# A change to a kernel

A Trainium2 kernel in Tile for eight cores. Each change is traced through the code before it is run; then its result is given, and at the end why.

## The inputs

From the reference program:

~~~python
D_MODEL = 1024
BATCH = 1
SEQ = 256
DEPTH = 2
CHUNK = 64
Q_BLOCK = 128
FOX_HEADS = 4
FOX_HEAD_DIM = 64
SB_HEADS = 4
SB_HEAD_DIM = 64
GDN_HEADS = 4
GDN_KEY_DIM = 128
GDN_VAL_DIM = 128
CONV_WIDTH = 4
FOX_W = FOX_HEADS * FOX_HEAD_DIM
SB_W = SB_HEADS * SB_HEAD_DIM
GDN_KW = GDN_HEADS * GDN_KEY_DIM
GDN_VW = GDN_HEADS * GDN_VAL_DIM
MIX_W = FOX_W + SB_W + GDN_VW
N_BRANCH = 3
FFN_HIDDEN = 2816
N_SUBLAYERS = 3
IN_SIZES = (FOX_W, FOX_W, FOX_W, FOX_HEADS,
            SB_W, SB_W, SB_W,
            2 * GDN_KW + GDN_VW, GDN_HEADS, GDN_HEADS,
            GDN_VW,
            N_BRANCH * D_MODEL)
IN_COLS = sum(IN_SIZES)
DEEPNORM_ALPHA = (2.0 * DEPTH) ** 0.25
DEEPNORM_BETA = (8.0 * DEPTH) ** -0.25
LN_EPS = 1e-5
RMS_EPS = 1e-6
kernel_name = 'hybrid_fox_sb_gdn_macaron_deepnorm'
_drawn_inputs = setup_float32
def setup_float32(seed: int = 0) -> dict:
    key = jax.random.key(0)
    ks = jax.random.split(key, 20)
    f32 = jnp.float32
    def nrm(k, shape, s):
        return jax.random.normal(k, shape, f32) * s
    x = nrm(ks[0], (BATCH, SEQ, D_MODEL), 1.0)
    c = nrm(ks[1], (BATCH, D_MODEL), 1.0)
    w_ada = nrm(ks[2], (DEPTH, D_MODEL, N_SUBLAYERS * 3 * D_MODEL), 0.2 * D_MODEL ** -0.5)
    b_ada = nrm(ks[3], (DEPTH, N_SUBLAYERS * 3 * D_MODEL), 0.02)
    ln_g = 1.0 + nrm(ks[4], (DEPTH, N_SUBLAYERS, D_MODEL), 0.02)
    ln_b = nrm(ks[5], (DEPTH, N_SUBLAYERS, D_MODEL), 0.02)
    ffn_w_up = nrm(ks[6], (DEPTH, 2, D_MODEL, 2 * FFN_HIDDEN), D_MODEL ** -0.5)
    ffn_w_down = nrm(ks[7], (DEPTH, 2, FFN_HIDDEN, D_MODEL), DEEPNORM_BETA * FFN_HIDDEN ** -0.5)
    w_in = nrm(ks[8], (DEPTH, D_MODEL, IN_COLS), D_MODEL ** -0.5)
    b_forget = jax.random.uniform(ks[9], (DEPTH, FOX_HEADS), f32, 1.0, 5.0)
    conv_w = nrm(ks[10], (DEPTH, CONV_WIDTH, 2 * GDN_KW + GDN_VW), CONV_WIDTH ** -0.5)
    gdn_a_log = jnp.log(jax.random.uniform(ks[11], (DEPTH, GDN_HEADS), f32, 1.0, 16.0))
    dt = jnp.exp(jax.random.uniform(ks[12], (DEPTH, GDN_HEADS), f32, math.log(1e-3), math.log(1e-1)))
    gdn_dt_bias = dt + jnp.log(-jnp.expm1(-dt))
    gdn_norm_g = 1.0 + nrm(ks[13], (DEPTH, GDN_VAL_DIM), 0.02)
    w_branch = jnp.concatenate([nrm(ks[14], (DEPTH, FOX_W, D_MODEL), FOX_W ** -0.5),
                                nrm(ks[15], (DEPTH, SB_W, D_MODEL), SB_W ** -0.5),
                                nrm(ks[16], (DEPTH, GDN_VW, D_MODEL), GDN_VW ** -0.5)], axis=1)
    w_o = nrm(ks[17], (DEPTH, D_MODEL, D_MODEL), DEEPNORM_BETA * D_MODEL ** -0.5)
    return {'x': x, 'c': c, 'w_ada': w_ada, 'b_ada': b_ada, 'ln_g': ln_g, 'ln_b': ln_b,
            'ffn_w_up': ffn_w_up, 'ffn_w_down': ffn_w_down, 'w_in': w_in, 'b_forget': b_forget,
            'conv_w': conv_w, 'gdn_a_log': gdn_a_log, 'gdn_dt_bias': gdn_dt_bias,
            'gdn_norm_g': gdn_norm_g, 'w_branch': w_branch, 'w_o': w_o}
def setup_float32(seed=0):
    import zlib
    import numpy as np
    out = dict(_drawn_inputs(seed))
    spreads = {}
    factors = {'b_ada': 3.203, 'gdn_norm_g': 8.0}
    for name, (base, spread) in spreads.items():
        noise = np.random.default_rng([zlib.crc32(name.encode()), seed]).standard_normal(out[name].shape)
        drawn = base * np.exp(spread * noise) if base else spread * noise
        out[name] = __import__('jax').numpy.asarray(drawn.astype(out[name].dtype))
    for name, factor in factors.items():
        out[name] = (out[name] * factor).astype(out[name].dtype)
    return out
def setup_inputs():
    return {k: jnp.asarray(v).astype(jnp.bfloat16) for k, v in setup_float32(0).items()}
~~~

## The kernel

This version passes the check below. Parts that the changes do not touch are left out, as marked.

~~~python
import numpy as np
import ml_dtypes
from concourse import mybir
import concourse.bass as bass
BF = mybir.dt.bfloat16
F32 = mybir.dt.float32
AF = mybir.ActivationFunctionType
OP = mybir.AluOpType
AX = mybir.AxisListType
GROUP = [list(range(8))]
ALL8 = ("core_a", "core_b", "hbm")
H4 = ("core_a", "core_b")
# ... lines 13 to 16 left out
HID = 352
GATE_COLS = 3596
# ... lines 19 to 28 left out
def _const_tables():
    i = np.arange(128)[:, None]
    j = np.arange(128)[None, :]
    ident = np.eye(128)
# ... lines 33 to 40 left out
    cb = np.concatenate(cols, axis=1).astype(ml_dtypes.bfloat16)
# ... lines 42 to 44 left out
    am = np.concatenate([fox, sbm], axis=2).astype(ml_dtypes.bfloat16)
# ... lines 46 to 54 left out
def kernel(tc, ins, outs):
    nc = tc.nc
    PE, V, A, P, SP = nc.tensor, nc.vector, nc.scalar, nc.gpsimd, nc.sync
    out = outs[0]
    pid = nc.partition_id()
    head = pid // 2
    half = pid % 2
    cb_np, am_np, sel_np = _const_tables()
    cb_d = nc.inline_tensor(cb_np, name="cbtab")
# ... lines 64 to 70 stand in the diff
        cin = wt.tile([128, 8], BF, name="cin")
        vr = wt.tile([32, 128], BF, name="vr")
        br = wt.tile([72, 2, 128], BF, name="br")
        lnr = wt.tile([96, 128], BF, name="lnr")
        cb = wt.tile([128, 13 * 128], BF, name="cb")
        am = wt.tile([128, 512], BF, name="am")
        selc = wt.tile([128, 16], F32, name="selc")
# ... lines 78 to 122 stand in the diff
            c = wt.tile([128, 4, 128], BF, name=f"wcc{l}")
            o = wt.tile([128, 1024], BF, name=f"wo{l}")
# ... lines 125 to 173 stand in the diff
        lm1 = cb[:, 640:768]
        def lmt(n):
            return cb[:, 768 + 128 * n:896 + 128 * n]
        def two(ap):
            return ap.unsqueeze(1).broadcast_to([128, 2, 128])
        sc = wk.tile([128, 8], BF, name="sc")
        A.activation(out=sc[:], in_=cin[:], func=AF.Silu)
        def to_cols(src, n, name):
            pv = psum((128, 1024), BF)
            PE.transpose(pv[:, 0:n], src, ident[0:n, 0:n])
            t = wk.tile([128, n], F32, name=name)
            V.tensor_copy(t[:], pv[:, 0:n])
            return t
        def own(src, n, name):
            t = wk.tile([128, n], F32, name=name)
            V.tensor_copy(t[:].unsqueeze(2), src[:, 0:8 * n].rearrange("p (a b) -> p a b", b=8)[:, :, bass.ds(pid, 1)])
# ... lines 190 to 249 stand in the diff
            return sca[i + 1][:, 0:1] if i < 5 else ln_g(5)
        def all_gather(out_ap, in_ap, pattern):
            with tc.collective(replica_groups=GROUP, shared_outs=[out_ap], sems=1) as cc:
                (s,) = cc.sems
                inc = cc.remote_dma_broadcast_einops(out_ap, in_ap, remote_sem=s, repeat=pattern)
                cc.wait_inc(s, inc, acquire=[out_ap])
        def all_to_all(out_ap, in_ap):
            with tc.collective(replica_groups=GROUP, shared_outs=[out_ap], sems=1) as cc:
# ... lines 258 to 271 stand in the diff
        for j in range(2):
            for k in range(8):
                PE.matmul(pm0[:, j:j + 1], lhsT=wada_a[:, k, j, :], rhs=sc[:, k:k + 1], start=(j == 0 and k == 0), stop=(j == 1 and k == 7))
        m0 = wk.tile([128, 2], F32, name="m0")
        V.tensor_tensor(out=m0[:], in0=pm0[:, 0:2], in1=bo[:], op=OP.add)
        V.tensor_scalar(out=m0[:, 1:2], in0=m0[:, 1:2], scalar1=1.0, scalar2=None, op0=OP.add)
        px = psum((128, 1024), BF)
        for t in range(2):
            PE.transpose(px[:, 128 * t:128 * t + 128], xs[:, t, :], ident)
        ax = rot.tile([128, 256], F32, name="ax", tag="ax")
        A.mul(out=ax[:], in_=px[:, 0:256], mul=ALPHA)
        zb = rot.tile([128, 256], BF, name="za", tag="za")
# ... lines 284 to 293 stand in the diff
            V.tensor_tensor(out=st[:, 8:10], in0=st[:, 0:2], in1=st[:, 0:2], op=OP.mult)
            V.tensor_tensor(out=st[:, 4:6], in0=st[:, 2:4], in1=st[:, 8:10], op=OP.subtract)
            V.tensor_scalar(out=st[:, 4:6], in0=st[:, 4:6], scalar1=LN_EPS, scalar2=None, op0=OP.max)
            A.activation(out=st[:, 10:12], in_=st[:, 4:6], func=AF.Ln)
            A.activation(out=st[:, 6:8], in_=st[:, 10:12], func=AF.Exp, scale=-0.5)
            if i < 6:
                dg = rot.tile([128, 2, 128], F32, name="dg", tag="dg", bufs=1)
                for t in range(2):
                    V.tensor_scalar(out=dg[:, t, :], in0=identf[:], scalar1=st[:, 6 + t:7 + t], scalar2=None, op0=OP.mult)
                pb = psum()
                PE.matmul(pb[:, 0:256], lhsT=onesf[:], rhs=dg[:].rearrange("p t n -> p (t n)"), start=True, stop=True)
                rb = rot.tile([128, 256], F32, name="rb", tag="rb")
# ... lines 306 to 312 left out
            ms = rot.tile([33, 256], BF, name="ms", tag="ms")
# ... lines 314 to 326 left out
        for q in range(2):
            t = wk.tile([128, 2, 33], BF, name=f"mst{q}")
            P.memset(t[:], 0.0)
            msts.append(t)
        identf = wk.tile([128, 128], F32, name="identf")
# ... lines 332 to 344 stand in the diff
                with tc.collective(replica_groups=GROUP, shared_outs=[rec[:]], sems=1) as cc:
                    inc = cc.remote_dma_broadcast_einops(rec[:], pay[:], remote_sem=cc.sems[0], rearrange="R p S f -> S p R f")
                    cc.wait_inc(cc.sems[0], inc, acquire=[rec[:]])
            else:
                dst = adar[ada_l]
                with tc.collective(replica_groups=GROUP, shared_outs=[rec[:], dst[:]], sems=2) as cc:
                    inc2 = cc.remote_dma_broadcast_einops(dst[:], adap[ada_l][:], remote_sem=cc.sems[1], repeat="R p f -> S p R f")
                    inc = cc.remote_dma_broadcast_einops(rec[:], pay[:], remote_sem=cc.sems[0], rearrange="R p S f -> S p R f")
                    cc.wait_inc(cc.sems[1], inc2, acquire=[dst[:]])
                    cc.wait_inc(cc.sems[0], inc, acquire=[rec[:]])
# ... lines 355 to 363 stand in the diff
            P.tensor_scalar(out=axa[:], in0=ax[:], scalar1=a_next(i), scalar2=None, op0=OP.mult)
            za = rot.tile([128, 256], BF, name="za", tag="za")
            V.scalar_tensor_tensor(out=za[:], in0=ys[:, 0:256], scalar=s2a[:], in1=axa[:], op0=OP.mult, op1=OP.add)
# ... lines 367 to 387 stand in the diff
            t = rot.tile([128, 256], F32, name="axt", tag="axt")
            P.tensor_tensor(out=t[:], in0=z[:], in1=rb[:], op=OP.mult)
            V.tensor_tensor(out=t[:], in0=t[:], in1=nb[:, 0:256], op=OP.add)
            gb = wk.tile([128, 2], F32, name=f"gb{i}")
            P.tensor_scalar(out=gb[:, 0:1], in0=ln_g(i), scalar1=ALPHA, scalar2=None, op0=OP.mult)
            P.tensor_scalar(out=gb[:, 1:2], in0=ln_b(i), scalar1=ALPHA, scalar2=None, op0=OP.mult)
            n = rot.tile([128, 256], F32, name="ax", tag="ax")
            P.tensor_scalar(out=n[:], in0=t[:], scalar1=gb[:, 0:1], scalar2=gb[:, 1:2], op0=OP.mult, op1=OP.add)
# ... lines 396 to 432 stand in the diff
                    PE.matmul(yp[j // 2][:, 256 * (j % 2):256 * (j % 2) + 256], lhsT=wd[0:sz, k, 128 * j:128 * j + 128],
                              rhs=hs[k][0:sz], start=(k == 0 and j % 2 == 0), stop=(k == 2 and j % 2 == 1))
            if norm is not None:
                return yp, st, rb
            return yp
        def mixer_consts(l):
            c = {}
            ea = wk.tile([128, 1], F32, name=f"ea{l}")
            A.activation(out=ea[:], in_=alog_raw[:, l:l + 1], func=AF.Exp)
            sl = wk.tile([128, 6], F32, name=f"sl{l}")
# ... lines 443 to 453 left out
            P.memset(gx[:, :, 0:3], 0.0)
            qz = wk.tile([128, 2, 128], BF, name=f"qz{l}")
            P.memset(qz[:], 0.0)
            vz = wk.tile([128, 2, 2, 128], BF, name=f"vz{l}")
            P.memset(vz[:], 0.0)
            return dict(S=S, dgc=dgc, bs=bs, rows=rows, gx=gx, qz=qz, vz=vz)
        def mixer(l, U, awb, aws, st, ms, rb, c):
            w, ws = win[l], wsc[l]
            S, rows, gx, qz, vz = c["S"], c["rows"], c["gx"], c["qz"], c["vz"]
# ... lines 463 to 478 stand in the diff
            V.tensor_scalar(out=y[:], in0=y[:], scalar1=c["bs"][0:65], scalar2=selc[0:65, 6:7], op0=OP.add, op1=OP.mult)
            sil = []
            for t, col in enumerate((0, 128, 256)):
                ps = proj(col)
                V.tensor_tensor(out=gx[:, t, 3:259], in0=ps[:, 0:256], in1=rb, op=OP.mult)
# ... lines 484 to 539 left out
            V.tensor_tensor(out=v2(X), in0=v2(tmp2), in1=two(ident), op=OP.add)
            V.tensor_tensor(out=v2(tmp), in0=v2(LT), in1=two(lmt(0)), op=OP.mult)
            V.tensor_tensor(out=v2(XT), in0=v2(tmp), in1=two(ident), op=OP.add)
            cts = []
            for n in range(1, 7):
# ... lines 545 to 550 stand in the diff
            pq2 = proj(512)
            hs = bass.ds(half * 128, 128)
            V.scalar_tensor_tensor(out=qz[0:64, 0, :], in0=pq2[0:64, hs], scalar=0.125, in1=rb[0:64, hs], op0=OP.mult, op1=OP.mult)
            V.scalar_tensor_tensor(out=qz[64:128, 1, :], in0=pq2[64:128, hs], scalar=0.125, in1=rb[64:128, hs], op0=OP.mult, op1=OP.mult)
            for t in range(2):
# ... lines 556 to 562 stand in the diff
                pT = psum()
                for t in range(2):
                    s_ = slice(128 * t, 128 * t + 128)
                    PE.matmul(pT[:, s_], lhsT=cts[n][:, s_], rhs=X[:, s_], start=True, stop=True)
                T = rot.tile([128, 256], BF, name="T", tag="T")
                V.tensor_copy(T[:], pT[:, 0:256])
                pXT = psum()
                PE.matmul(pXT[:, 0:256], lhsT=ident, rhs=XT[:], start=True, stop=False)
# ... lines 571 to 677 left out
            c0, c1 = slice(0, 128), slice(128, 256)
# ... lines 679 to 686 left out
            pst = psum()
# ... lines 688 to 700 left out
            A.activation(out=osq[:], in_=po[:, hs], func=AF.Square)
            og = wtile([128, 128], F32, "og")
            V.tensor_tensor(out=og[:], in0=po[:, hs], in1=ge[:, hs], op=OP.mult)
            pms = psum()
            PE.matmul(pms[:, 0:128], lhsT=ones, rhs=osq[:], start=True, stop=True)
            rs = wtile([128, 128], F32, "rs")
            V.scalar_tensor_tensor(out=rs[:], in0=pms[:, 0:128], scalar=1.0 / 128, in1=eq[:], op0=OP.mult, op1=OP.add)
            A.activation(out=rs[:], in_=rs[:], func=AF.Ln)
# ... lines 709 to 715 stand in the diff
                py = psum()
                for hh in range(4):
                    PE.matmul(py[:, 0:256].rearrange("p (b n) -> p b n", b=2), lhsT=wb[:, hh, :], rhs=orec[:, 2 * hh:2 * hh + 2, a, :], start=(hh == 0), stop=(hh == 3))
                ys.append(py)
            ma = wtile([128, 256], F32, "ma")
            mb = wtile([128, 256], F32, "mb")
            V.scalar_tensor_tensor(out=ma[:], in0=gts[0][:], scalar=1.0, in1=ys[0][:, 0:256], op0=OP.add, op1=OP.mult)
            V.scalar_tensor_tensor(out=mb[:], in0=gts[1][:], scalar=1.0, in1=ys[1][:, 0:256], op0=OP.add, op1=OP.mult)
            P.tensor_tensor(out=ma[:], in0=ma[:], in1=mb[:], op=OP.add)
            mc = wtile([128, 256], F32, "mc")
            V.scalar_tensor_tensor(out=mc[:], in0=gts[2][:], scalar=1.0, in1=ys[2][:, 0:256], op0=OP.add, op1=OP.mult)
            mg = wtile([128, 256], BF, "mg")
            V.tensor_tensor(out=mg[:], in0=ma[:], in1=mc[:], op=OP.add)
            yp = [psum() for _ in range(4)]
            for j in range(8):
                PE.matmul(yp[j // 2][:, 256 * (j % 2):256 * (j % 2) + 256], lhsT=wo[l][:, 128 * j:128 * j + 128], rhs=mg[:], start=True, stop=True)
            return yp
        def rows_of(i):
            if i == 6:
# ... lines 735 to 746 stand in the diff
            awb, aws = aw
# ... lines 748 to 763 stand in the diff
            for hh in range(2):
                ps = psum()
                for r in range(4):
                    PE.matmul(ps[:, 128 * r:128 * r + 128], lhsT=U[:, 4 * hh + r, 128 * t:128 * t + 128], rhs=ident, start=(r == 0), stop=False)
                PE.matmul(ps[:], lhsT=ms[:, 128 * t:128 * t + 128], rhs=gbf[0:33, 512 * hh:512 * hh + 512], start=False, stop=True)
                if hh == 0:
                    A.activation(out=ot[:, t, 512 * hh:512 * hh + 512], in_=ps[:], func=AF.Copy, scale=st[:, 6 + t:7 + t])
# ... lines 771 to 773 left out
~~~

## The check

Each version is built for the chip and then run in the instruction-level simulator with its race detector on. The run must end, and the outputs must be finite and agree with the reference within bounds. A version can fail by a data race, a semaphore race, a deadlock, NaN or inf, wrong values, a read of memory that it has not written, or a refusal by the build. The simulator fills memory that was never written with NaN and refuses most reads of bytes that still belong to an earlier tile. Tile gives a tile its slot at its first write; tiles of one tag take their slots in the order in which the code first writes them, while other ready work may be reordered; a deadlock over slots is found when the kernel is built.

## Change 1, to the kernel above

~~~diff
--- before.py
+++ after.py
@@ -64,7 +64,8 @@
     am_d = nc.inline_tensor(am_np, name="amtab")
     sel_d = nc.inline_tensor(sel_np, name="seltab")
     with tc.sbuf_pool(name="wt", bufs=1) as wt, tc.sbuf_pool(name="wk", bufs=1) as wk, \
-         tc.sbuf_pool(name="rot", bufs=2) as rot, tc.psum_pool(name="ps", bufs=8) as psp:
+         tc.sbuf_pool(name="rot", bufs=2) as rot, tc.psum_pool(name="ps", bufs=8) as psp, \
+         tc.manual_schedule(engines={mybir.EngineType.Activation, mybir.EngineType.SP}):
         def psum(shape=(128, 512), dt=F32):
             return psp.tile(list(shape), dt, name="ps", tag="ps")
         xs = wt.tile([128, 2, 128], BF, name="xs")
@@ -78,45 +79,53 @@
         scr = wt.tile([128, 2, 12], BF, name="scr")
         V.memset(vr[:], 0.0)
         SP.dma_start(out=cin[:], in_=ins["c"][0].rearrange("(p k) -> p k", p=128))
-        wada_a = wt.tile([128, 8, 2, 128], BF, name="wada_a")
-        wada = [wt.tile([128, 8, 896 + 256 * l], BF, name=f"wada{l}", tag="wada", bufs=1) for l in range(1)]
+        wada_a = wt.tile([128, 8, 2, 128], BF, name="wada_a", tag="wada1", bufs=1)
+        wada = [wt.tile([128, 8, n], BF, name=f"wada{q}", tag=f"wada{q // 2}", bufs=1) for q, n in enumerate((384, 512, 1152))]
         wsrc = [ins["w_ada"][l].rearrange("(p k) n -> p k n", p=128) for l in range(2)]
         for j in range(2):
             SP.dma_start(out=wada_a[:, :, j, :], in_=wsrc[0][:, :, bass.ds(pid * 128 + 1024 * j, 128)])
         A.dma_start(out=cb[:, 0:128], in_=cb_d[:, 0:128])
         A.dma_start(out=xs[:], in_=ins["x"][0].rearrange("(t p) d -> p t d", p=128))
-        for l in range(2):
-            A.dma_start(out=br[:, l, :], in_=ins["b_ada"][l].rearrange("(j n) -> j n", n=128))
+        A.dma_start(out=br[:, 0, :], in_=ins["b_ada"][0].rearrange("(j n) -> j n", n=128))
         A.dma_start(out=selc[:], in_=sel_d[:, :])
-        A.dma_start(out=lnr[0:48, :], in_=ins["ln_g"].rearrange("l s (j n) -> (l s j) n", n=128))
-        A.dma_start(out=lnr[48:96, :], in_=ins["ln_b"].rearrange("l s (j n) -> (l s j) n", n=128))
         wup, wdn, win, wsc, wfa, wsb, wcc, wo = {}, {}, {}, {}, {}, {}, {}, {}
+        ev = [None]
+        def gate(inst):
+            ev[0] = inst
+        def ld(out, in_):
+            i = SP.dma_start(out=out, in_=in_)
+            if ev[0] is not None:
+                tc.add_manual_dep(i.ins, ev[0].ins.name, mybir.DependencyInfo(mybir.DependencyClass.Sync, mybir.DependencyReason.DATA), reason="load window")
+                ev[0] = None
         def load_up(l, f):
             t = wt.tile([128, 8, 2 * HID], BF, name="wup", tag="wup", bufs=2)
             src = ins["ffn_w_up"][l, f].rearrange("(k p) n -> p k n", p=128)
-            SP.dma_start(out=t[:, :, 0:HID], in_=src[:, :, bass.ds(pid * HID, HID)])
-            SP.dma_start(out=t[:, :, HID:], in_=src[:, :, bass.ds(pid * HID + 8 * HID, HID)])
+            ld(t[:, :, 0:HID], src[:, :, bass.ds(pid * HID, HID)])
+            ld(t[:, :, HID:], src[:, :, bass.ds(pid * HID + 8 * HID, HID)])
             wup[(l, f)] = t
         def load_down(l, f):
             t = wt.tile([128, 3, 1024], BF, name="wdn", tag="wdn", bufs=2)
             src = ins["ffn_w_down"][l, f]
-            SP.dma_start(out=t[:, 0:2, :], in_=src[0:256].rearrange("(k p) n -> p k n", p=128))
-            SP.dma_start(out=t[0:96, 2, :], in_=src[256:352])
+            ld(t[:, 0:2, :], src[0:256].rearrange("(k p) n -> p k n", p=128))
+            ld(t[0:96, 2, :], src[256:352])
             wdn[(l, f)] = t
-        def load_in(l):
-            t = wt.tile([128, 8, 1280], BF, name="win", tag="win", bufs=1)
-            s = wt.tile([128, 8, 65], BF, name="wsc", tag="wsc", bufs=2)
+        def load_in(l, part):
             src = ins["w_in"][l].rearrange("(k p) n -> p k n", p=128)
-            P.memset(s[:], 0.0)
-            for dst, col in ((0, 2052), (128, 1540), (256, 2564)):
-                SP.dma_start(out=t[:, :, dst:dst + 128], in_=src[:, :, bass.ds(head * 128 + col, 128)])
+            if part == 0:
+                t = wt.tile([128, 8, 1280], BF, name="win", tag="win", bufs=1)
+                s = wt.tile([128, 8, 65], BF, name="wsc", tag="wsc", bufs=2)
+                P.memset(s[:], 0.0)
+                win[l], wsc[l] = t, s
+            t = win[l]
+            if part < 2:
+                for dst, col in (((0, 2052), (128, 1540)), ((256, 2564),))[part]:
+                    ld(t[:, :, dst:dst + 128], src[:, :, bass.ds(head * 128 + col, 128)])
+                return
             for dst, col in ((384, 256), (448, 1028), (512, 0), (576, 772), (640, 512), (704, 1284)):
-                SP.dma_start(out=t[:, :, dst:dst + 64], in_=src[:, :, bass.ds(head * 64 + col, 64)])
-            SP.dma_start(out=t[:, :, 768:896], in_=src[:, :, bass.ds(head * 128 + 3084, 128)])
+                ld(t[:, :, dst:dst + 64], src[:, :, bass.ds(head * 64 + col, 64)])
+            ld(t[:, :, 768:896], src[:, :, bass.ds(head * 128 + 3084, 128)])
             for g in range(3):
-                SP.dma_start(out=t[:, :, 896 + 128 * g:1024 + 128 * g],
-                             in_=src[:, :, bass.ds(pid * 128 + GATE_COLS + 1024 * g, 128)])
-            win[l], wsc[l] = t, s
+                ld(t[:, :, 896 + 128 * g:1024 + 128 * g], src[:, :, bass.ds(pid * 128 + GATE_COLS + 1024 * g, 128)])
         def load_out(l):
             a = wt.tile([128, 4, 128], BF, name=f"wfa{l}")
             b = wt.tile([128, 4, 128], BF, name=f"wsb{l}")
@@ -125,49 +134,65 @@
             P.memset(a[64:128], 0.0)
             P.memset(b[0:64], 0.0)
             br = ins["w_branch"][l]
-            SP.dma_start(out=a[0:64], in_=br[0:256].rearrange("(h p) n -> p h n", p=64))
-            SP.dma_start(out=b[64:128], in_=br[256:512].rearrange("(h p) n -> p h n", p=64))
-            SP.dma_start(out=c[:], in_=br[512:1024].rearrange("(h p) n -> p h n", p=128))
-            SP.dma_start(out=o[:], in_=ins["w_o"][l])
+            ld(a[0:64], br[0:256].rearrange("(h p) n -> p h n", p=64))
+            ld(b[64:128], br[256:512].rearrange("(h p) n -> p h n", p=64))
+            ld(c[:], br[512:1024].rearrange("(h p) n -> p h n", p=128))
+            ld(o[:], ins["w_o"][l])
             wfa[l], wsb[l], wcc[l], wo[l] = a, b, c, o
         load_up(0, 0)
-        SP.dma_start(out=cb[:, 128:], in_=cb_d[:, 128:])
-        SP.dma_start(out=selc[:], in_=sel_d[:, :])
-        SP.dma_start(out=am[:], in_=am_d[bass.ds(half, 1)].rearrange("o p k -> (o p) k"))
         gbf = wt.tile([128, 1024], BF, name="gbf")
         bias_raw = wt.tile([128, 2], BF, name="bias_raw")
         alog_raw = wt.tile([128, 2], BF, name="alog_raw")
         P.memset(gbf[:], 0.0)
         P.memset(bias_raw[:], 0.0)
         P.memset(alog_raw[:], 0.0)
-        load_down(0, 0)
-        SP.dma_start(out=wada[0][:], in_=wsrc[0][:, :, bass.ds(pid * 896 + 2048, 896)])
-        for l in range(2):
-            wrow = ins["w_in"][l, bass.ds(pid * 128, 128)]
-            A.dma_start(out=scr[:, l, 0:4], in_=wrow[:, 768:772])
-            A.dma_start(out=scr[:, l, 4:12], in_=wrow[:, 3076:3084])
-        for l in range(2):
-            for t in range(3):
-                SP.dma_start(out=vr[12 * l + 4 * t:12 * l + 4 * t + 4, :],
-                             in_=ins["conv_w"][l][:, bass.ds(head * 128 + 512 * t, 128)])
-        SP.dma_start(out=vr[24:26, :], in_=ins["gdn_norm_g"][:, :])
-        SP.dma_start(out=bias_raw[0:1, :], in_=ins["b_forget"].rearrange("l o -> o l"))
-        SP.dma_start(out=bias_raw[64:65, :], in_=ins["gdn_dt_bias"].rearrange("l o -> o l"))
-        SP.dma_start(out=alog_raw[64:65, :], in_=ins["gdn_a_log"].rearrange("l o -> o l"))
-        load_in(0)
-        load_out(0)
-        load_up(0, 1)
-        wada.append(wt.tile([128, 8, 1152], BF, name="wada1", tag="wada", bufs=1))
-        SP.dma_start(out=wada[1][:], in_=wsrc[1][:, :, bass.ds(pid * 1152, 1152)])
-        load_down(0, 1)
-        load_up(1, 0)
-        load_down(1, 0)
-        load_in(1)
-        load_out(1)
-        load_up(1, 1)
-        load_down(1, 1)
-        SP.dma_start(out=gbf[0:1, :], in_=ins["ln_g"][1, 2:3, :])
-        SP.dma_start(out=gbf[32:33, :], in_=ins["ln_b"][1, 2:3, :])
+        def load_w0():
+            for l in range(2):
+                wrow = ins["w_in"][l, bass.ds(pid * 128, 128)]
+                ld(scr[:, l, 0:4], wrow[:, 768:772])
+                ld(scr[:, l, 4:12], wrow[:, 3076:3084])
+            load_down(0, 0)
+            ld(wada[0][:], wsrc[0][:, :, bass.ds(pid * 384 + 2048, 384)])
+            load_in(0, 0)
+            ld(lnr[0:48, :], ins["ln_g"].rearrange("l s (j n) -> (l s j) n", n=128))
+            ld(lnr[48:96, :], ins["ln_b"].rearrange("l s (j n) -> (l s j) n", n=128))
+            ld(br[:, 1, :], ins["b_ada"][1].rearrange("(j n) -> j n", n=128))
+            for l in range(2):
+                for t in range(3):
+                    ld(vr[12 * l + 4 * t:12 * l + 4 * t + 4, :], ins["conv_w"][l][:, bass.ds(head * 128 + 512 * t, 128)])
+            ld(vr[24:26, :], ins["gdn_norm_g"][:, :])
+            ld(bias_raw[0:1, :], ins["b_forget"].rearrange("l o -> o l"))
+            ld(bias_raw[64:65, :], ins["gdn_dt_bias"].rearrange("l o -> o l"))
+            ld(alog_raw[64:65, :], ins["gdn_a_log"].rearrange("l o -> o l"))
+            ld(cb[:, 128:], cb_d[:, 128:])
+            ld(am[:], am_d[bass.ds(half, 1)].rearrange("o p k -> (o p) k"))
+            ld(gbf[0:1, :], ins["ln_g"][1, 2:3, :])
+            ld(gbf[32:33, :], ins["ln_b"][1, 2:3, :])
+        def loads_after(what, inst):
+            gate(inst)
+            if what == ("U", 0):
+                load_w0()
+            elif what == ("A2A", 0):
+                load_in(0, 1)
+            elif what == ("U", 1):
+                load_in(0, 2)
+                load_out(0)
+                ld(wada[1][:], wsrc[0][:, :, bass.ds(pid * 512 + 5120, 512)])
+                load_up(0, 1)
+                load_down(0, 1)
+                load_up(1, 0)
+            elif what == ("U", 2):
+                ld(wada[2][:], wsrc[1][:, :, bass.ds(pid * 1152, 1152)])
+            elif what == ("U", 3):
+                load_down(1, 0)
+                load_in(1, 0)
+                load_in(1, 1)
+            elif what == ("U", 4):
+                load_in(1, 2)
+                load_out(1)
+                load_up(1, 1)
+                load_down(1, 1)
+            ev[0] = None
         ident = cb[:, 0:128]
         ones = cb[:, 128:256]
         m_l, m_lt, m_it = cb[:, 256:384], cb[:, 384:512], cb[:, 512:640]
@@ -190,60 +215,62 @@
             return t
         bc0 = to_cols(br[:, 0, :], 72, "bc0")
         bo = own(bc0, 2, "bo")
-        lnc, lno = None, None
         def ln_g(i):
             return lno[:, i:i + 1]
         def ln_b(i):
             return lno[:, 6 + i:7 + i]
         sca = {}
         abst = {}
-        payw = [19, 9]
         adap, adar = {}, {}
-        def ada_cols(l):
-            n = 7 + 2 * l
+        AG_ = ((0, 16, 3), (0, 40, 4), (1, 0, 9))
+        modt = [wk.tile([128, 9, 8], F32, name=f"mod{l}") for l in range(2)]
+        def ada_cols(q):
+            l, c0, n = AG_[q]
             ps = psum()
             for j in range(n):
                 for k in range(8):
-                    PE.matmul(ps[:, j:j + 1], lhsT=wada[l][:, k, 128 * j:128 * j + 128], rhs=sc[:, k:k + 1], start=(j == 0 and k == 0), stop=(j == n - 1 and k == 7))
-            t = wk.tile([128, payw[l]], F32, name=f"adap{l}")
+                    PE.matmul(ps[:, j:j + 1], lhsT=wada[q][:, k, 128 * j:128 * j + 128], rhs=sc[:, k:k + 1], start=(j == 0 and k == 0), stop=(j == n - 1 and k == 7))
+            w = n + (12 if q == 0 else 0)
+            t = wk.tile([128, w], F32, name=f"adap{q}")
             V.tensor_copy(t[:, 0:n], ps[:, 0:n])
-            if l == 0:
-                V.tensor_copy(t[:, 7:19].bitcast(BF), scr[:].rearrange("p l n -> p (l n)"))
-            adap[l] = t
-            adar[l] = wk.tile([128, 8, payw[l]], F32, name=f"adar{l}")
-        def ada_use(l):
-            n = 7 + 2 * l
-            mod = wk.tile([128, 9, 8], F32, name=f"mod{l}")
+            if q == 0:
+                P.tensor_copy(t[:, n:].bitcast(BF), scr[:].rearrange("p l n -> p (l n)"))
+            adap[q] = t
+            adar[q] = wk.tile([128, 8, w], F32, name=f"adar{q}")
+        def ada_use(q):
+            l, c0, n = AG_[q]
+            subs = ((1,), (2,), (0, 1, 2))[q]
+            mod = modt[l]
             mf = mod[:].rearrange("p a b -> p (a b)")
-            bc = bc0 if l == 0 else bc1
-            rv = adar[l][:, :, 0:n]
-            V.tensor_tensor(out=mf[:, 72 - 8 * n:].rearrange("p (r j) -> p r j", r=8), in0=rv, in1=bc[:, 72 - 8 * n:72].rearrange("p (r j) -> p r j", r=8), op=OP.add)
-            if l == 0:
-                V.memset(mf[:, 0:16], 0.0)
-            mo = own(mf, 9, f"mo{l}")
-            t = wk.tile([128, 3, 4], F32, name=f"sca{l}")
-            V.tensor_scalar(out=t[:, :, 2], in0=mo[:, 2::3], scalar1=0.5, scalar2=0.5, op0=OP.mult, op1=OP.add)
-            s0 = 1 - l
-            if l == 0:
-                V.memset(t[:, 0, 0:1], 0.0)
-            for s in range(s0, 3):
-                V.scalar_tensor_tensor(out=t[:, s, 0:1], in0=mo[:, 3 * s + 1:3 * s + 2], scalar=1.0, in1=ln_g(3 * l + s - 1), op0=OP.add, op1=OP.mult)
-            for s in range(3):
-                sca[3 * l + s] = t[:, s, :]
-            m1 = wk.tile([128, 3, 8], F32, name=f"m1p{l}")
-            st = wk.tile([128, 3, 8, 33], BF, name=f"abst{l}")
-            P.memset(st[:], 0.0)
-            p0 = 3 * l - 1
-            g = lnc[:, 8 * (p0 + s0):8 * (p0 + 3)].rearrange("p (a b) -> p a b", b=8)
-            b = lnc[:, 48 + 8 * (p0 + s0):48 + 8 * (p0 + 3)].rearrange("p (a b) -> p a b", b=8)
-            P.tensor_scalar(out=m1[:], in0=mod[:, 1::3, :], scalar1=1.0, scalar2=None, op0=OP.add)
-            P.tensor_tensor(out=st[:, s0:3, :, 0], in0=m1[:, s0:3], in1=g, op=OP.mult)
-            P.tensor_tensor(out=m1[:, s0:3], in0=m1[:, s0:3], in1=b, op=OP.mult)
-            P.tensor_tensor(out=st[:, s0:3, :, 32], in0=m1[:, s0:3], in1=mod[:, 3 * s0::3, :], op=OP.add)
-            for s in range(s0, 3):
-                abst[3 * l + s] = st[:, s]
+            bc = bcs[l]
+            sl = slice(c0, c0 + 8 * n)
+            V.tensor_tensor(out=mf[:, sl].rearrange("p (r j) -> p r j", r=8), in0=adar[q][:, :, 0:n], in1=bc[:, sl].rearrange("p (r j) -> p r j", r=8), op=OP.add)
+            w0, nw = c0 // 8, n
+            mo = wk.tile([128, n], F32, name=f"mo{q}")
+            V.tensor_copy(mo[:].unsqueeze(2), mod[:, w0:w0 + n, bass.ds(pid, 1)])
+            for w in range(w0, w0 + n):
+                i = 3 * l + w // 3
+                if i not in sca:
+                    sca[i] = wk.tile([128, 3], F32, name=f"sca{i}")
+                if w % 3 == 1:
+                    V.scalar_tensor_tensor(out=sca[i][:, 0:1], in0=mo[:, w - w0:w - w0 + 1], scalar=1.0, in1=ln_g(i - 1), op0=OP.add, op1=OP.mult)
+                elif w % 3 == 2:
+                    V.tensor_scalar(out=sca[i][:, 2:3], in0=mo[:, w - w0:w - w0 + 1], scalar1=0.5, scalar2=0.5, op0=OP.mult, op1=OP.add)
+            for s in subs:
+                i = 3 * l + s
+                st = absts[i]
+                t = wk.tile([128, 8], F32, name=f"m1p{i}")
+                P.tensor_scalar(out=t[:], in0=mod[:, 3 * s + 1, :], scalar1=1.0, scalar2=None, op0=OP.add)
+                P.tensor_tensor(out=st[:, :, 0], in0=t[:], in1=lnc[:, 8 * i - 8:8 * i], op=OP.mult)
+                P.tensor_tensor(out=t[:], in0=t[:], in1=lnc[:, 40 + 8 * i:48 + 8 * i], op=OP.mult)
+                P.tensor_tensor(out=st[:, :, 32], in0=t[:], in1=mod[:, 3 * s, :], op=OP.add)
+                abst[i] = st
+        absts = {}
+        for i in range(1, 6):
+            absts[i] = wk.tile([128, 8, 33], BF, name=f"abst{i}")
+            P.memset(absts[i][:], 0.0)
         def pick_scalars(l):
-            rec = adar[0][:, :, 7:19].bitcast(BF)
+            rec = adar[0][:, :, 3:15].bitcast(BF)
             for q, row in enumerate((0, 32, 64)):
                 P.tensor_copy(wsc[l][:, :, row:row + 1], rec[:, :, bass.ds(head + 12 * l + 4 * q, 1)])
         def a_next(i):
@@ -258,14 +285,14 @@
                 (s,) = cc.sems
                 inc = cc.remote_dma_broadcast_einops(out_ap, in_ap, remote_sem=s, rearrange="R p S f -> S p R f")
                 cc.wait_inc(s, inc, acquire=[out_ap])
-        def awb_rows(i, w, ncols, name):
+        def awb_rows(i, w, base, ncols, name):
             t = rot.tile([33, ncols], BF, name=name, tag="awb" + str(ncols), bufs=1)
             st = abst[i]
             for c0 in range(0, ncols, 512):
                 n = min(512, ncols - c0)
                 ps = psum()
                 for k in range(8):
-                    PE.matmul(ps[0:33, 0:n], lhsT=st[:, k, :], rhs=w[:, k, c0:c0 + n], start=(k == 0), stop=(k == 7))
+                    PE.matmul(ps[0:33, 0:n], lhsT=st[:, k, :], rhs=w[:, k, base + c0:base + c0 + n], start=(k == 0), stop=(k == 7))
                 A.copy(out=t[:, c0:c0 + n], in_=ps[0:33, 0:n])
             return t
         pm0 = psum()
@@ -284,10 +311,6 @@
         V.tensor_scalar(out=zb[:], in0=px[:, 0:256], scalar1=m0[:, 1:2], scalar2=m0[:, 0:1], op0=OP.mult, op1=OP.add)
         U = rot.tile([128, 8, 256], BF, name="U", tag="U")
         all_gather(U[:], zb[:], "R p f -> S p R f")
-        lnc = to_cols(lnr[:], 96, "lnc")
-        lno = own(lnc, 12, "lno")
-        bc1 = to_cols(br[:, 1, :], 72, "bc1")
-        vc = to_cols(vr[:], 32, "vc")
         def norm_terms(i, strec):
             st = wk.tile([128, 12], F32, name=f"st{i}")
             V.tensor_reduce(out=st[:, 0:4], in_=strec[:].rearrange("p r f -> p f r"), axis=AX.X, op=OP.add)
@@ -332,13 +355,14 @@
         onesf = wk.tile([128, 128], F32, name="onesf")
         P.tensor_copy(identf[:], ident)
         P.memset(onesf[:], 1.0)
-        def finish(i, yparts, ax, ada_l, rows_fn, last_set):
+        stc = wk.tile([128, 2], BF, name="stc")
+        P.memset(stc[:, 0:1], -1.0 / 1024)
+        P.memset(stc[:, 1:2], 1.0 / 1024)
+        def finish(i, yparts, ax, ada_l, rows_fn, _u):
             pay = rot.tile([128, 8, 256], BF, name="pay", tag="pay", bufs=1)
             for q in range(4):
-                if q % 2 == 0:
-                    A.copy(out=pay[:, 2 * q:2 * q + 2, :], in_=yparts[q][:].rearrange("p (a n) -> p a n", a=2))
-                else:
-                    V.tensor_copy(pay[:, 2 * q:2 * q + 2, :], yparts[q][:].rearrange("p (a n) -> p a n", a=2))
+                A.copy(out=pay[:, 2 * q, :], in_=yparts[q][:, 0:256])
+                V.tensor_copy(pay[:, 2 * q + 1, :], yparts[q][:, 256:512])
             A.preload_act_table_set("natural_log_exp_and_others")
             rec = rot.tile([128, 8, 256], BF, name="rec", tag="rec", bufs=1)
             if ada_l is None:
@@ -355,9 +379,11 @@
                 ada_use(ada_l)
                 if ada_l == 0:
                     pick_scalars(0)
+            aw = rows_fn() if ada_l is None or ada_l == 1 else None
             ys = psum()
             for r in range(8):
-                PE.matmul(ys[:, 0:256], lhsT=ident, rhs=rec[:, r, :], start=(r == 0), stop=(r == 7))
+                mm = PE.matmul(ys[:, 0:256], lhsT=ident, rhs=rec[:, r, :], start=(r == 0), stop=(r == 7))
+            loads_after(("A2A", i), mm)
             s2a = wk.tile([128, 1], F32, name=f"s2a{i}")
             V.tensor_tensor(out=s2a[:], in0=sca[i][:, 2:3], in1=a_next(i), op=OP.mult)
             axa = rot.tile([128, 256], F32, name="axa", tag="axa")
@@ -367,21 +393,23 @@
             U = rot.tile([128, 8, 256], BF, name="U", tag="U")
             strec = rot.tile([128, 8, 4], F32, name="strec", tag="strec")
             z = rot.tile([128, 256], F32, name="z", tag="z")
-            z2 = rot.tile([128, 256], F32, name="z2", tag="z2")
+            zb = rot.tile([128, 2, 256], BF, name="zb", tag="zb")
             sp = rot.tile([128, 4], F32, name="stpay", tag="stpay")
+            V.scalar_tensor_tensor(out=zb[:, 0, :], in0=ys[:, 0:256], scalar=sca[i][:, 2:3], in1=ax[:], op0=OP.mult, op1=OP.add)
+            V.tensor_tensor(out=zb[:, 1, :], in0=zb[:, 0, :], in1=zb[:, 0, :], op=OP.mult)
+            pst = psum()
+            for a in range(2):
+                for t in range(2):
+                    PE.matmul(pst[:, 2 * a + t:2 * a + t + 1], lhsT=zb[:, a, 128 * t:128 * t + 128], rhs=stc[:, a:a + 1], start=(a + t == 0), stop=(a + t == 2))
+            V.tensor_tensor(out=sp[:], in0=pst[:, 0:4], in1=selc[:, 10:14], op=OP.add)
             V.scalar_tensor_tensor(out=z[:], in0=ys[:, 0:256], scalar=sca[i][:, 2:3], in1=ax[:], op0=OP.mult, op1=OP.add)
-            A.activation(out=z2[:], in_=z[:], func=AF.Square)
-            pst = psum()
-            for a, src in enumerate((z, z2)):
-                for t in range(2):
-                    PE.matmul(pst[:, 2 * a + t:2 * a + t + 1], lhsT=src[:, 128 * t:128 * t + 128], rhs=selc[:, 8 + a:9 + a], start=(a + t == 0), stop=(a + t == 2))
-            V.tensor_tensor(out=sp[:], in0=pst[:, 0:4], in1=selc[:, 10:14], op=OP.add)
             with tc.collective(replica_groups=GROUP, shared_outs=[U[:], strec[:]], sems=2) as cc:
                 inc = cc.remote_dma_broadcast_einops(U[:], za[:], remote_sem=cc.sems[0], repeat="R p f -> S p R f")
                 inc2 = cc.remote_dma_broadcast_einops(strec[:], sp[:], remote_sem=cc.sems[1], repeat="R p f -> S p R f")
                 cc.wait_inc(cc.sems[0], inc, acquire=[U[:]])
                 cc.wait_inc(cc.sems[1], inc2, acquire=[strec[:]])
-            aw = rows_fn()
+            if aw is None:
+                aw = rows_fn()
             return U, strec, z, aw
         def next_ax(i, z, rb, st):
             nb = mean_bc(st)
@@ -396,37 +424,53 @@
             return n
         TILES = ((0, 128), (128, 128), (256, 96))
         def ffn(l, f, U, awb, norm):
-            w, wd = wup[(l, f)], wdn[(l, f)]
-            pre = []
-            for off, sz in TILES:
+            w = wup[(l, f)]
+            hs = []
+            for n, (off, sz) in enumerate(TILES):
+                pre = []
                 for base in (0, HID):
                     ps = psum()
                     for k in range(8):
-                        PE.matmul(ps[0:sz, 0:256], lhsT=w[:, k, base + off:base + off + sz], rhs=U[:, k, :],
-                                  start=(k == 0), stop=(k == 7 and awb is None))
+                        mm = PE.matmul(ps[0:sz, 0:256], lhsT=w[:, k, base + off:base + off + sz], rhs=U[:, k, :],
+                                       start=(k == 0), stop=(k == 7 and awb is None))
+                        if k == 0 and n == 0 and base == 0:
+                            loads_after(("U", 3 * l + f * 2), mm)
                     pre.append(ps)
-            if norm is not None:
-                st, ms, rb = norm()
-            A.preload_act_table_set("silu_and_others")
-            hs = []
-            for n, (off, sz) in enumerate(TILES):
-                g, u = pre[2 * n:2 * n + 2]
-                if awb is not None:
-                    for ps, base in ((g, 0), (u, HID)):
-                        PE.matmul(ps[0:sz, 0:256], lhsT=awb[:, base + off:base + off + sz], rhs=ms[:], start=False, stop=True)
-                sg = rot.tile([128, 256], BF, name="sg", tag="sg")
-                h = rot.tile([128, 256], BF, name=f"h{off}", tag=f"h{off}")
-                if awb is None:
-                    A.activation(out=sg[0:sz], in_=g[0:sz, 0:256], func=AF.Silu)
-                    V.tensor_tensor(out=h[0:sz], in0=u[0:sz, 0:256], in1=sg[0:sz], op=OP.mult)
+                if n == 0:
+                    P0 = pre
+                    if norm is None:
+                        A.preload_act_table_set("silu_and_others")
+                        todo = ((0, P0),)
+                    else:
+                        todo = ()
+                elif n == 1:
+                    if norm is not None:
+                        st, ms, rb = norm()
+                        A.preload_act_table_set("silu_and_others")
+                        todo = ((0, P0), (1, pre))
+                    else:
+                        todo = ((1, pre),)
                 else:
-                    tg = rot.tile([128, 256], F32, name="tg", tag="tg")
-                    tu = rot.tile([128, 256], BF, name="tu", tag="tu")
-                    V.tensor_tensor(out=tg[0:sz], in0=g[0:sz, 0:256], in1=rb[0:sz], op=OP.mult)
-                    A.activation(out=sg[0:sz], in_=tg[0:sz], func=AF.Silu)
-                    V.tensor_tensor(out=tu[0:sz], in0=u[0:sz, 0:256], in1=rb[0:sz], op=OP.mult)
-                    V.tensor_tensor(out=h[0:sz], in0=tu[0:sz], in1=sg[0:sz], op=OP.mult)
-                hs.append(h)
+                    todo = ((2, pre),)
+                for m, (g, u) in todo:
+                    off_, sz_ = TILES[m]
+                    if awb is not None:
+                        for ps, base in ((g, 0), (u, HID)):
+                            PE.matmul(ps[0:sz_, 0:256], lhsT=awb[:, base + off_:base + off_ + sz_], rhs=ms[:], start=False, stop=True)
+                    sg = rot.tile([128, 256], BF, name="sg", tag="sg")
+                    h = rot.tile([128, 256], BF, name=f"h{off_}", tag=f"h{off_}")
+                    if awb is None:
+                        A.activation(out=sg[0:sz_], in_=g[0:sz_, 0:256], func=AF.Silu)
+                        V.tensor_tensor(out=h[0:sz_], in0=u[0:sz_, 0:256], in1=sg[0:sz_], op=OP.mult)
+                    else:
+                        tg = rot.tile([128, 256], F32, name="tg", tag="tg")
+                        tu = rot.tile([128, 256], BF, name="tu", tag="tu")
+                        V.tensor_tensor(out=tg[0:sz_], in0=g[0:sz_, 0:256], in1=rb[0:sz_], op=OP.mult)
+                        A.activation(out=sg[0:sz_], in_=tg[0:sz_], func=AF.Silu)
+                        V.tensor_tensor(out=tu[0:sz_], in0=u[0:sz_, 0:256], in1=rb[0:sz_], op=OP.mult)
+                        V.tensor_tensor(out=h[0:sz_], in0=tu[0:sz_], in1=sg[0:sz_], op=OP.mult)
+                    hs.append(h)
+            wd = wdn[(l, f)]
             yp = [psum() for _ in range(4)]
             for k, (off, sz) in enumerate(TILES):
                 for j in range(8):
@@ -463,16 +507,20 @@
             s_a, s_b, s_g, s_f, s_lb, s_ng = (S[0:97, v, :] for v in range(6))
             def wtile(shape, dt, name):
                 return rot.tile(shape, dt, name=name, tag="m_" + name, bufs=1)
+            awb2 = []
             def proj(col):
                 ps = psum()
                 for k in range(8):
                     PE.matmul(ps[:, 0:256], lhsT=w[:, k, col:col + 128], rhs=U[:, k, :], start=(k == 0), stop=False)
-                PE.matmul(ps[:, 0:256], lhsT=awb[:, col:col + 128], rhs=ms[:], start=False, stop=True)
+                a, o = (awb, col) if col < 384 else (awb2[0], col - 384)
+                PE.matmul(ps[:, 0:256], lhsT=a[:, o:o + 128], rhs=ms[:], start=False, stop=True)
                 return ps
             A.preload_act_table_set("silu_and_others")
             pr = psum()
             for k in range(8):
-                PE.matmul(pr[0:65, 0:256], lhsT=ws[:, k, :], rhs=U[:, k, :], start=(k == 0), stop=False)
+                mm = PE.matmul(pr[0:65, 0:256], lhsT=ws[:, k, :], rhs=U[:, k, :], start=(k == 0), stop=False)
+                if k == 0:
+                    loads_after(("U", 3 * l + 1), mm)
             PE.matmul(pr[0:65, 0:256], lhsT=aws[:, :], rhs=ms[:], start=False, stop=True)
             y = wtile([65, 256], F32, "y")
             V.tensor_tensor(out=y[:], in0=pr[0:65, 0:256], in1=rb[0:65], op=OP.mult)
@@ -545,6 +593,7 @@
                 ct = wtile([128, 256], BF, f"ct{n}")
                 (V if n == 1 else P).tensor_tensor(out=v2(ct), in0=v2(LT), in1=two(lmt(n)), op=OP.mult)
                 cts.append(ct)
+            awb2.append(awb_rows(3 * l + 1, w, 384, 896, f"awbr{l}"))
             pk2 = proj(384)
             kT = wtile([128, 256], BF, "kT")
             V.tensor_tensor(out=kT[:], in0=pk2[:, 0:256], in1=rb, op=OP.mult)
@@ -556,7 +605,7 @@
                 pvt = psum()
                 for k in range(8):
                     PE.matmul(pvt[:, 0:128], lhsT=U[:, k, 128 * t:128 * t + 128], rhs=w[:, k, 640:768], start=(k == 0), stop=False)
-                PE.matmul(pvt[:, 0:128], lhsT=ms[:, 128 * t:128 * t + 128], rhs=awb[:, 640:768], start=False, stop=True)
+                PE.matmul(pvt[:, 0:128], lhsT=ms[:, 128 * t:128 * t + 128], rhs=awb2[0][:, 256:384], start=False, stop=True)
                 for a in range(2):
                     A.activation(out=vz[:, t, a, 64 * a:64 * a + 64], in_=pvt[:, 64 * a:64 * a + 64], func=AF.Copy, scale=st[:, 6 + t:7 + t])
             for n in range(6):
@@ -709,7 +758,7 @@
             A.activation(out=rs[:], in_=rs[:], func=AF.Exp, scale=-0.5)
             A.preload_act_table_set("silu_and_others")
             V.tensor_tensor(out=opay[:, 1, :], in0=og[:], in1=rs[:], op=OP.mult)
-            orec = rot.tile([128, 8, 2, 128], BF, name="orec", tag="orec", bufs=1)
+            orec = rot.tile([128, 8, 2, 128], BF, name="orec", tag="rec", bufs=1)
             all_gather(orec[:].rearrange("p r a n -> p r (a n)"), opay[:].rearrange("p a n -> p (a n)"), "R p f -> S p R f")
             ys = []
             for wb, a in ((wfa[l], 0), (wsb[l], 0), (wcc[l], 1)):
@@ -735,12 +784,19 @@
                 return None, None
             l, s = divmod(i, 3)
             if s == 1:
-                return awb_rows(i, win[l], 1280, f"awb{i}"), awb_rows(i, wsc[l], 65, f"aws{i}")
-            return awb_rows(i, wup[(l, s // 2)], 2 * HID, f"awb{i}"), None
+                if l == 1:
+                    pick_scalars(1)
+                return awb_rows(i, win[l], 0, 384, f"awb{i}"), awb_rows(i, wsc[l], 0, 65, f"aws{i}")
+            return awb_rows(i, wup[(l, s // 2)], 0, 2 * HID, f"awb{i}"), None
+        yp = ffn(0, 0, U, None, None)
         ada_cols(0)
-        yp = ffn(0, 0, U, None, None)
+        lnc = to_cols(lnr[:], 96, "lnc")
+        lno = own(lnc, 12, "lno")
+        bo0 = own(bc0, 9, "bo0")
+        bcs = [bc0, to_cols(br[:, 1, :], 72, "bc1")]
+        vc = to_cols(vr[:], 32, "vc")
+        sca[0] = wk.tile([128, 3], F32, name="sca0")
         U, strec, z, aw = finish(0, yp, ax, 0, lambda: rows_of(1), None)
-        pick_scalars(1)
         mc = {0: mixer_consts(0)}
         for i in range(1, 6):
             l, s = divmod(i, 3)
@@ -748,16 +804,15 @@
             if s == 1:
                 st, ms, rb = norm_terms(i, strec)
                 ax = next_ax(i - 1, z, rb, st)
-                with tc.manual_schedule(engines={mybir.EngineType.Activation}):
-                    yp = mixer(l, U, awb, aws, st, ms, rb[:], mc[l])
+                yp = mixer(l, U, awb, aws, st, ms, rb[:], mc[l])
             else:
                 yp, st, rb = ffn(l, s // 2, U, awb, lambda: norm_terms(i, strec))
                 ax = next_ax(i - 1, z, rb, st)
-            if i == 1:
-                ada_cols(1)
+            if i in (1, 2):
+                ada_cols(i)
             if i == 2:
                 mc[1] = mixer_consts(1)
-            U, strec, z, aw = finish(i, yp, ax, 1 if i == 1 else None, lambda: rows_of(i + 1), None)
+            U, strec, z, aw = finish(i, yp, ax, i if i in (1, 2) else None, lambda: rows_of(i + 1), None)
         st, ms, _ = norm_terms(6, strec)
         ot = rot.tile([128, 2, 1024], BF, name="ot", tag="pay", bufs=1)
         for t in range(2):
~~~

### Trace

**Step 1. The hunks.**
- The pool line adds `manual_schedule` over Activation and SP for the whole kernel.
- Loads: `wada` becomes three tiles on tags `wada0`/`wada1`, and `wada_a` joins `wada1`. `ld`, `gate` and `loads_after` window the SP loads. `load_in` is split into three parts. `lnr`, `br[:, 1]`, `scr`, `vr`, `cb[:, 128:]`, `am` and `gbf` move into `load_w0`.
- Ada: payloads of 3, 4 and 9 columns, with new `modt`, `absts` and per-sublayer `sca`.
- `awb_rows` gains `base`; `lnc`, `lno`, `bcs` and `vc` move to the main sequence.
- `finish`: the copies out of PSUM split A/V inside one bank, statistics come from bf16 `zb` and `stc`, and `rows_fn` may run earlier.
- `ffn`: tiles are consumed progressively.
- Mixer: `awb2` covers columns 384 and up; `orec` takes tag `rec`.
- Main: new call order, with `pick_scalars(1)` inside `rows_of(4)`.

**Step 2. Can in-order A and SP block themselves?** A and SP now issue in code order. A data dependency runs from earlier code to later code, so it makes no cycle. The one new kind of edge is `tc.add_manual_dep(i.ins, ev[0].ins.name, ...)`: a load waits for a PE matmul. `loads_after` is called after that matmul is created, so this edge points backward in code too. The first gate, `("U", 0)`, needs `U`, `load_up(0, 0)` and nothing from `load_w0`. `load_up(0, 0)` runs while `ev[0]` is None. The gate does not feed itself.

**Step 3. Load windows against readers.**
- U0, in `ffn(0, 0)`: `wdn(0,0)`, `wada[0]`, `win[0]` columns 0:256, `wsc[0]`. `wd = wdn[(l, f)]` now sits after the tile loop, so the key exists.
- A2A 0: `win[0]` columns 256:384. `rows_of(1)` reads 0:384, but in `finish(0)` `ada_l` is 0, so `aw` is None until the end, after that load.
- U1, in mixer 0: the rest of `win[0]`, `wada[1]`, `wup(0,1)`, `wdn(0,1)`, `wup(1,0)`. `rows_of(2)` in `finish(1)` reads `wup(0,1)`; `ada_cols(1)` follows the mixer.
- U2: `wada[2]`, read by `ada_cols(2)` after that ffn.
- U3: `wdn(1,0)`, `win[1]` 0:384 and `wsc[1]`. `rows_of(4)` in `finish(3)` reads exactly these after `pick_scalars(1)`.
- U4: the remainder of `win[1]`, `wup(1,1)` and `wdn(1,1)`; `rows_of(5)` comes in `finish(4)`.
- `ffn(1,1)` raises key 5, which loads nothing.

Every printed reader finds its key and its bytes.

**Step 4. Slots of the weight tags.** `wup`, two buffers: (0,0), (0,1), (1,0), (1,1). The third needs (0,0), whose matmuls ended before mixer 0. The fourth needs (0,1), used in sublayer 2 and requested at U4. `wdn` follows the same pattern. `win[1]` replaces `win[0]` at U3, after mixer 0. Tag `wada0`: `wada[1]` waits for `ada_cols(0)`, which is earlier code. Tag `wada1`: `wada[2]` waits for the `wada_a` readers in `pm0`. Each release precedes the new first write in code, so no slot cycle appears.

**Step 5. Moved constants.** Does anything read `cb[:, 128:]` before `load_w0`? Earlier printed uses are `ident`, which is `cb[:, 0:128]`, loaded by A; `ones` and the masks serve the mixer. `lnc`, `lno`, `bcs` and `vc` are assigned after `ffn(0, 0)`, hence after their loads, and before `finish(0)` and `mixer_consts(0)`. `scr` is read by `P.tensor_copy` in `ada_cols(0)`, also after. The removed SP load of `selc` leaves the A one. The memsets of `vr`, `gbf` and `bias_raw` precede their loads, and Tile orders overlapping writes.

**Step 6. Ada indexing.** q=0: 8·384 = 3072 columns from 2048, chunks 16..39, `mf[16:40]`, words 2, 3, 4. q=1: 8·512 = 4096 from 5120, chunks 40..71, words 5..8. q=2: 9216, all nine words. Rank-major `r`, then `j`, matches the column order.
Scalars: word 2 gives `sca[0]` column 2; word 4 `sca[1]` column 0; word 5 `sca[1]` column 2; words 7 and 8 `sca[2]`. `finish(0)` reads `sca[0][:, 2:3]` and `sca[1][:, 0:1]`, both from q=0. `finish(1)` reads `sca[1]` column 2 and `sca[2]` column 0, both from q=1. `finish(2)` reads `sca[3]` column 0, from q=2. Words 0 and 1 of `modt[0]` are never written; is either read? `mo` starts at `w0` = 2, and `absts[1]` takes words 3 and 4, so no.
The `ln_b` slice `40 + 8 * i` equals 48 + 8(i−1), and `absts` tiles are cleared whole. The payload is 3 + 12 words, and 12 fp32 words hold the 24 bf16 of `scr`; `pick_scalars` reads `3:15`. It closes.

**Step 7. PSUM reads in `finish`.** A reads columns 0:256 and V reads 256:512 of one bank. The Trainium skill's PSUM page says two reading engines in one bank and quadrant collide even on disjoint columns. So are these ordered? Tile's bank tracker serializes any same-bank pair of two engines within a tensor; both reads are of tile `yparts[q]`, so they run one after the other.

**Step 8. Statistics.** `zb` is bf16 [128, 2, 256], and `stc` bf16 holds ∓1/1024, exact powers of two. Each matmul has `lhsT` [128,128] and `rhs` [128,1], both bf16, into fp32 `pst`. The first matmul clears the bank's bits; the next three hit other columns with clear bits and overwrite. Does the sign of column 0 agree with the table? The lines defining `selc` 8 and 9 are left out; variance uses `st[:, 2:4]` minus the square, which needs +1/1024 in the second. The sign of the first feeds `mean_bc`, whose body is unprinted, so that one rests on an unseen table. Rounding to bf16 gives independent relative errors near 2^-9, averaged over 1024 features; only the statistics use it, while `z` stays fp32.

**Step 9. `ffn` order and PSUM slots.** Without norm, tile 0 is consumed at n=0, 1 at n=1 and 2 at n=2. With norm, four banks stay open while `norm()` takes its own, then `todo` consumes tiles 0 and 1. Previously six stayed open. The next two tiles and four `yp` follow releases in code order. `hs` is appended 0, 1, 2, and `sz_`/`off_` belong to the consumed tile.

**Step 10. Mixer split.** `awb2.append(awb_rows(3 * l + 1, w, 384, 896, ...))` precedes `proj(384)`. The value rows `[:, 256:384]` are old 640:768. 384 + 896 = 1280. Lines 484–539 and 571–677 are left out; the three printed early projections have columns 0, 128 and 256, all below 384.

**Step 11. `orec` on tag `rec`, one buffer.** Both are 8·256·2 = 4096 bytes. Could a peer write `orec` over `rec` still being read? `rec`'s readers are the eight `ys` matmuls, before the mixer. `tc.collective` names `orec` in `shared_outs`, and a collective has ready signals that peers wait for, so a peer sends only after the slot is ready. The following `rec` likewise waits for the `py` matmuls.

**Step 12. Space.** `wada` tags go from 18432 + 4096 to 8192 + 18432, +4096. Sharing `rec` returns 4096. `awb` 2560 becomes 768 + 1792; `zb` equals `z2`. The rest is tens of bytes to a few hundred, with `abst` shrinking. Growth is about zero.

**Step 13. Weighing.** No fault follows from the printed lines. The riskiest new access is the remote write of `orec` into the bytes of `rec`, closed by `shared_outs=[out_ap]` in `all_gather`. What remains is the unseen sign of the mean column and hidden `proj` calls. The forecast is that the version passes.

Verdict before the run: it passes the check (chance of passing: 80 in 100).

### Result

The version passed the check.

## Why change 1 passed

A near version read memory that it had not written, or went out of bounds:

~~~text
concourse.bass_interp.WorkerFailure: Worker process crashed during simulation: 3 (exit code 1), 4 (exit code 1), 5 (exit code 1), 6 (exit code 1), 7 (exit code 1), 8 (exit code 1)
Worker 3 raised RuntimeError: Attempt to read data for sbuf tensor win_219 (id: 43) accessed memory that's partially uninitialized
(The other workers' errors are in this exception's `raised`, and on stderr.)
~~~

From that version to this one:

~~~diff
--- before.py
+++ after.py
@@ -286,5 +286,5 @@
                 inc = cc.remote_dma_broadcast_einops(out_ap, in_ap, remote_sem=s, rearrange="R p S f -> S p R f")
                 cc.wait_inc(s, inc, acquire=[out_ap])
-        def awb_rows(i, w, ncols, name):
+        def awb_rows(i, w, base, ncols, name):
             t = rot.tile([33, ncols], BF, name=name, tag="awb" + str(ncols), bufs=1)
             st = abst[i]
@@ -293,5 +293,5 @@
                 ps = psum()
                 for k in range(8):
-                    PE.matmul(ps[0:33, 0:n], lhsT=st[:, k, :], rhs=w[:, k, c0:c0 + n], start=(k == 0), stop=(k == 7))
+                    PE.matmul(ps[0:33, 0:n], lhsT=st[:, k, :], rhs=w[:, k, base + c0:base + c0 + n], start=(k == 0), stop=(k == 7))
                 A.copy(out=t[:, c0:c0 + n], in_=ps[0:33, 0:n])
             return t
@@ -508,9 +508,11 @@
             def wtile(shape, dt, name):
                 return rot.tile(shape, dt, name=name, tag="m_" + name, bufs=1)
+            awb2 = []
             def proj(col):
                 ps = psum()
                 for k in range(8):
                     PE.matmul(ps[:, 0:256], lhsT=w[:, k, col:col + 128], rhs=U[:, k, :], start=(k == 0), stop=False)
-                PE.matmul(ps[:, 0:256], lhsT=awb[:, col:col + 128], rhs=ms[:], start=False, stop=True)
+                a, o = (awb, col) if col < 384 else (awb2[0], col - 384)
+                PE.matmul(ps[:, 0:256], lhsT=a[:, o:o + 128], rhs=ms[:], start=False, stop=True)
                 return ps
             A.preload_act_table_set("silu_and_others")
@@ -592,4 +594,5 @@
                 (V if n == 1 else P).tensor_tensor(out=v2(ct), in0=v2(LT), in1=two(lmt(n)), op=OP.mult)
                 cts.append(ct)
+            awb2.append(awb_rows(3 * l + 1, w, 384, 896, f"awbr{l}"))
             pk2 = proj(384)
             kT = wtile([128, 256], BF, "kT")
@@ -603,5 +606,5 @@
                 for k in range(8):
                     PE.matmul(pvt[:, 0:128], lhsT=U[:, k, 128 * t:128 * t + 128], rhs=w[:, k, 640:768], start=(k == 0), stop=False)
-                PE.matmul(pvt[:, 0:128], lhsT=ms[:, 128 * t:128 * t + 128], rhs=awb[:, 640:768], start=False, stop=True)
+                PE.matmul(pvt[:, 0:128], lhsT=ms[:, 128 * t:128 * t + 128], rhs=awb2[0][:, 256:384], start=False, stop=True)
                 for a in range(2):
                     A.activation(out=vz[:, t, a, 64 * a:64 * a + 64], in_=pvt[:, 64 * a:64 * a + 64], func=AF.Copy, scale=st[:, 6 + t:7 + t])
@@ -784,6 +787,6 @@
                 if l == 1:
                     pick_scalars(1)
-                return awb_rows(i, win[l], 1280, f"awb{i}"), awb_rows(i, wsc[l], 65, f"aws{i}")
-            return awb_rows(i, wup[(l, s // 2)], 2 * HID, f"awb{i}"), None
+                return awb_rows(i, win[l], 0, 384, f"awb{i}"), awb_rows(i, wsc[l], 0, 65, f"aws{i}")
+            return awb_rows(i, wup[(l, s // 2)], 0, 2 * HID, f"awb{i}"), None
         yp = ffn(0, 0, U, None, None)
         ada_cols(0)
~~~

The easiest place to break was `win`, which is now filled in three parts. `load_in(0, 2)` and `load_in(1, 2)` bring columns 384 and up, and they are called only from the `("U", 1)` and `("U", 4)` branches of `loads_after`, that is, after the mixer's first `pr` matmul has been written. `rows_of` for a mixer sublayer runs earlier, inside `finish`. At that point only columns 0:384 have been loaded.

The passing version therefore asks `rows_of` for `awb_rows(i, win[l], 0, 384, ...)` only. It builds the other 896 columns inside the mixer, with `awb2.append(awb_rows(3 * l + 1, w, 384, 896, ...))`, after the load has been written. Tile then orders those matmuls behind the load. 384 + 896 is the full 1280.

The near version called `awb_rows(i, win[l], 1280, ...)` from `rows_of`. Its first chunk, `c0` = 0 with `n` = 512, already crosses column 384. Tile cannot make a read wait for a write that comes later in the code. The message says a read of `win_219` touched memory that was partially uninitialized, which fits a tile with 384 of 1280 columns filled. The message does not name the matmul; likely it is this one, for sublayer 1, since `win[0]` is that slot's first tile.

On a chip. No chip run of this version is shown, and a pass in the simulator leaves that open.

The trace in hindsight. The forecast was right. Step 3 decided it, matching `rows_of(1)` with columns 0:384, and step 10 added the split. Step 3 is false at "reads exactly these": `rows_of(4)` reads `win[1]` 0:384 and `wsc[1]`, while `wdn(1,0)` is read by `ffn(1, 0)`. Its U1 and U4 lists also leave out `load_out`. Step 1 is false at "payloads of 3, 4 and 9 columns": those are the modulation columns, and `adap[0]` is 15 wide, as step 6 has it. Step 8's "averaged over 1024 features" holds for the finished statistics: `pst` sums one core's 128 partitions, and `norm_terms` adds the eight `strec` parts. Step 12's "tens of bytes to a few hundred" is loose but not wrong: `bo0` adds 36 bytes and `stc` 4, the three `adar` tiles take 480 + 128 + 288 = 896 against 608 + 288 = 896, and `abst` goes from 3168 to 2640. Step 8 also leaned on the unprinted sign of the mean column and step 10 on hidden `proj` calls; the pass settles both doubts for the simulator.

To carry over. When one weight load is split into parts issued at different points, list every reader of the tile with its column range and check that the part holding those columns is written earlier in the code, helpers that run ahead of the consumer included.
